# Transformer block with modulation, rotary sink attention, gated projection and feed-forward

A Trainium2 kernel in Tile, and a series of changes to it. Each change is traced through the code, then its result is given.

The first phase walks SEQ: weight chunks arrive by DMA in raw buffers, are split into a high and a low part, and are multiplied in three matmuls per tile, into six long-lived sums banks or into short-lived quarter banks that are added to acc. The entries of LATE are then multiplied by qkv, which finish the last three query chunks, while attention runs in the step loop with the output projection beside it; the feed-forward blocks and the normalisation follow. One Stream object issues weights and modulation chunks in the order of S.q, and S.pump limits how far the copies run ahead of the matmuls. All matmul results share the eight slots of the tag bank in psum. Tile adds the waits between engines and gives out slots, and a few order-only dependencies and pinned instructions fix the order where the schedule needs it.

## The inputs

The reference program's inputs, by name, type and shape:

~~~text
x: float32 [1, 256, 2048]
c: float32 [1, 2048]
positions: int32 [1, 256]
attn_w_qkv: float32 [1, 2048, 3072]
attn_b_qkv: float32 [1, 3072]
attn_sink: float32 [1, 32]
attn_w_o: float32 [1, 2048, 2048]
attn_b_o: float32 [1, 2048]
mlstm_w_in: float32 [0, 2048, 6160]
mlstm_b_in: float32 [0, 6160]
mlstm_norm_w: float32 [0, 2048]
mlstm_w_o: float32 [0, 2048, 2048]
mlstm_b_o: float32 [0, 2048]
mod_w: float32 [1, 2048, 12288]
mod_b: float32 [1, 12288]
mlp_w1: float32 [1, 2048, 8192]
mlp_b1: float32 [1, 8192]
mlp_w2: float32 [1, 8192, 2048]
mlp_b2: float32 [1, 2048]
ln_mix_g: float32 [1, 2048]
ln_mix_b: float32 [1, 2048]
ln_mlp_g: float32 [1, 2048]
ln_mlp_b: float32 [1, 2048]
~~~

## The kernel

This version passes the check below. Parts that the changes do not touch are left out, as marked.

~~~python
import math
from contextlib import ExitStack
import numpy as np
import concourse.bass as bass
import concourse.tile as tile
from concourse import mybir
from concourse._compat import with_exitstack
from concourse.masks import make_identity
F32 = mybir.dt.float32
F32R = mybir.dt.float32r
I32 = mybir.dt.int32
AF = mybir.ActivationFunctionType
OP = mybir.AluOpType
AX = mybir.AxisListType
PSUM = bass.MemoryType.PSUM
D = 2048
S = 256
NT = S // 128
NK = D // 128
QKV = 3072
FF = 8192
DH = 64
NH = 32
ALPHA = 2.0 ** 0.25
LN_EPS = 1e-5
NEG = -1.0e30
BLK = 4
PRE = 2
OUT_AT = 5
X_AT = 11
SLOT_FILL = (1, 1, 1, 1, 1, 1, 1, 2, 2, 2, 2, 2, 2, 2, 2, 2, 2, 2, 2, 2, 1, 0, 0)
MIXG = (1,) * 16
MIXP = tuple(int(k not in (4, 6, 8, 10, 12, 14)) for k in range(16))
FFG = (4, 4, 4, 4)
FFP = (2, 2, 4, 0)
GMP = 1
CORD = [4, 0, 5, 1, 2, 3]
UNITS = [(k, p) for k in range(NK) for p in range(3)]
RAWS = 5
MORE = 3
NHIGH = 5
NLOW = 5
VECS = 2
def mod_chunks():
    out = []
    for which, sizes, prods in (("m", MIXG, MIXP), ("f", FFG, FFP)):
        k0 = 0
        for nk, p in zip(sizes, prods):
            out += [("w" + which, p, k0, i) for i in range(2 * p)]
            out += [("c" + which, n, k, 0) for k in range(k0 + p, k0 + nk) for n in range(2)]
            k0 += nk
    for which, p in (("m", GMP), ("f", 0)):
        out += [("rg" + which, h, i, 0) for h in range(p) for i in range(8)]
        out += [("cg" + which, 0, k, 0) for k in range(8 * p, NK)]
    return {c: i for i, c in enumerate(out)}
MODS = mod_chunks()
SEQ = [(0, [1, 2]), (1, [3]), (2, []), ((0, 3), [4]), ((0, 4), [5]), (3, [6]), (4, [7]), (5, []), ((1, 3), [8]), ((1, 4), [9]), (6, [10]), (7, [11]), (8, [12]), ((2, 3), [13]), (9, [14]), (10, [15]), (11, [])]
XK = {0: 2, 2: 2, 4: 4, 8: 4, 12: 4}
def first_loads():
    out = [("m", 0, 0), ("m", 0, 1)]
    for n, ks in SEQ:
        out.append(("w", n))
        out += [("m", k, i) for k in ks for i in range(2)]
    return out
def first_order():
    cost = dict(gP=1.1, gD=2.37, r=.27, c=.3, a=.16, H=.55, T=.42, S=.42, h=1.0, l=1.18, u=1.37, e=.6, sp=.85, cp=.6)
    ops = {}
    def op(key, eng, after, rank, kind=None):
        ops[key] = eng, cost[kind or key[0]], after, rank
    for k in range(NK):
        g0, g1 = ("g", k, 0), ("g", k, 1)
        if MIXP[k]:
            op(g0, "PE", [("m", k, 0)], 0, "gP")
            op(g1, "PE", [("m", k, 1), g0], 0, "gP")
            op(("r", k), "ACT", [g1], 0)
            op(("c", k), "PE", [("r", k)], 0)
            op(("a", k), "DVE", [("c", k)], 0)
        else:
# ... lines 79 to 84 left out
    halves, last, freed = [], {"e": [("cp", 3)]}, []
    for n, _ in SEQ:
        q = type(n) is tuple
        for x in range(2):
            h, l = ("h", n, x), ("l", n, x)
# ... lines 90 to 97 left out
        for i in range(4):
            ks = range(4 * n[0], 4 * n[0] + 4) if q else [UNITS[4 * n + i][0]]
            after = [("l", n, i % 2 if q else i // 2)] + [("S", k) for k in ks] + last.get(q, [])
            if q and i % 2 == 0:
                after += last.get("e", [])
            op(("u", n, i), "PE", after, 3)
            last[q] = [("u", n, i)]
            if q and i % 2:
                op(("e", n, i // 2), "DVE" if n[0] else "ACT", [("u", n, i)], 1)
                last["e"] = [("e", n, i // 2)]
    for i in range(4):
        op(("sp", i), "PE", [("cp", i - 1)] if i else [("u", SEQ[0][0], 1)], 4)
        op(("cp", i), "ACT", [("sp", i)], 0)
    loads = first_loads()
# ... lines 112 to 114 left out
    while ops:
        while len(land) < len(loads) and slots:
            v = loads[len(land)]
            d = 2.47 * (1 + XK.get(v[1], 0) / 4 * (v[0] == "m" and v[2] == 0 and v[1] > 0))
            at = max(at, slots.pop(0) + 2.6) + d
            land[v] = at + .1
        best = None
        for key, (eng, d, after, rank) in ops.items():
# ... lines 123 to 131 left out
            else:
                if best is None or (round(t, 2), rank, ranks[key]) < best[0]:
                    best = (round(t, 2), rank, ranks[key]), key, t
        _, key, t = best
# ... lines 136 to 142 left out
ORDER_ONLY = mybir.DependencyInfo(mybir.DependencyClass.NoSync, mybir.DependencyReason.DATA)
@with_exitstack
def hybrid_kernel(ctx: ExitStack, tc: tile.TileContext, a, out: bass.AP):
    nc = tc.nc
    cst = ctx.enter_context(tc.tile_pool(name="cst", bufs=1))
    sml = ctx.enter_context(tc.tile_pool(name="sml", bufs=4))
    raws = ctx.enter_context(tc.tile_pool(name="raws", bufs=RAWS))
    whp = ctx.enter_context(tc.tile_pool(name="whp", bufs=NHIGH))
    wlp = ctx.enter_context(tc.tile_pool(name="wlp", bufs=NLOW))
    gen = ctx.enter_context(tc.tile_pool(name="gen", bufs=20))
    psum = ctx.enter_context(tc.tile_pool(name="psum", bufs=8, space=PSUM))
    def bank(name="pa"):
        return psum.tile([128, 512], F32, name=name, tag="bank")
    dram = ctx.enter_context(tc.tile_pool(name="dram", bufs=1, space=bass.MemoryType.DRAM))
    early = ExitStack()
    ctx.push(early.__exit__)
    raws2 = early.enter_context(tc.tile_pool(name="raws2", bufs=MORE))
    more = []
    def g4b(dt=F32):
        if not more:
            early.close()
            more.append(ctx.enter_context(tc.tile_pool(name="gen2", bufs=2 * MORE)))
        return more[0].tile([128, 1024], dt, tag="g4b", name="g4b")
    def g4(dt=F32):
        return gen.tile([128, 1024], dt, tag="g4", name="g4")
    def f32(x):
        return x.bitcast(F32)
    pack = cst.tile([128, 274], F32, name="pack")
# ... lines 171 to 176 left out
    ident = cst.tile([128, 128], F32, name="ident")
# ... lines 178 to 181 left out
    eps = cst.tile([128, 1], F32, name="eps")
    nc.vector.memset(eps, LN_EPS)
    both = cst.tile([128, 2], F32, name="both")
# ... lines 185 to 188 left out
    nsnk = cst.tile([128, NH], F32, name="nsnk")
    nc.vector.tensor_scalar_mul(nsnk, snk, -1.0)
    cact = cst.tile([128, NK], F32, name="cact")
# ... lines 192 to 194 left out
    def masks():
        msk = cst.tile([128, NT, NT * 128], F32, name="msk")
        nc.gpsimd.memset(msk, 0.0)
        nc.gpsimd.affine_select(out=msk[:, 0, 128:], in_=msk[:, 0, 128:], compare_op=OP.is_ge, fill=NEG, base=0,
                                pattern=[[-1, 128]], channel_multiplier=1)
        nc.gpsimd.affine_select(out=msk[:, 1, :128], in_=msk[:, 1, :128], compare_op=OP.is_ge, fill=NEG, base=0,
                                pattern=[[1, 128]], channel_multiplier=-1)
        return msk
    trig = cst.tile([128, 2, 3, NT, 32], F32, name="trig")
    def rotary_tables():
        tmp = g4()
        posf = cst.tile([128, NT], F32, name="posf")
# ... lines 207 to 242 left out
        def split():
            nc.vector.tensor_copy(hl, raw[:, :512])
            nc.vector.tensor_sub(hl[32:32 + m], raw[32:32 + m, :512], f32(hl[32:32 + m]))
            nc.scalar.copy(sel, one)
        def add(ps, c):
            nc.tensor.matmul(ps, sel[:, c * 128:c * 128 + 128], hl, start=False, stop=True)
        return split, add
    def bias_all(src, b):
        for h in range(2):
            nc.gpsimd.dma_start(b[h], src[:, h * 1024:h * 1024 + 1024].partition_broadcast(128))
        return lambda c: b[c // 2][:, (c % 2) * 512:(c % 2) * 512 + 512]
    cb = cst.tile([128, D], F32, name="cb")
    class Stream:
# ... lines 256 to 270 left out
        def plan(self, src, use=None, kept=0):
            self.q.append((src, use, kept))
        def loads(self):
            while len(self.raw) < len(self.q) and self.free:
                if len(self.raw) in self.side:
                    self.side.pop(len(self.raw))()
                self.home.append(self.free.pop(0))
                r = self.home[-1].tile([128, 2048], F32, name="raw")
                nc.sync.dma_start(r, self.q[len(self.raw)][0])
                self.raw.append(r)
        def freed(self, n):
            if self.deep or self.home[n] is raws:
                self.free.append(self.home[n])
        def pinned(self, i):
            if self.pin:
                tc.keep_in_program_order(i)
        def low(self):
            n = len(self.ls)
            r, kept = self.src[n]
            l = (g4, g4b)[kept - 1](F32R) if kept else wlp.tile([128, 1024], F32R, name="wl")
            self.pinned(nc.vector.tensor_sub(l, r, f32(self.hs[n])))
            self.ls.append(l)
            if n % 2:
                self.freed(self.of[n])
        def pump(self, vecs, must=0):
            while len(self.ls) < must or self.at < len(self.q):
                self.loads()
                n = len(self.hs)
                if len(self.ls) < n - 1 and len(self.ls) - self.used < self.nl or len(self.ls) < min(must, n):
                    self.low()
                    continue
                if self.at >= len(self.q) or self.at == self.stop:
                    return
                assert self.at < len(self.raw)
                src, use, kept = self.q[self.at]
                if use is not None:
                    if not vecs and n >= must:
                        return
                    vecs = max(vecs - 1, 0)
                    use(self.raw[self.at])
                    self.at += 1
                    self.freed(self.at - 1)
                    continue
                if n >= must and (n - self.used >= self.nh or kept):
                    return
                if self.at in self.gated:
                    self.gated.pop(self.at)(self.raw[self.at])
                h = (g4, g4b)[kept - 1](F32R) if kept else whp.tile([128, 1024], F32R, name="wh")
                s = self.raw[self.at][:, n % 2 * 1024:n % 2 * 1024 + 1024]
                self.last[n] = nc.scalar.copy(h, s)
                self.pinned(self.last[n])
                self.hs.append(h)
                self.src.append((s, kept))
                self.of.append(self.at)
                self.at += n % 2
        def half(self, at):
            n = len(self.hs)
            h = whp.tile([128, 1024], F32R, name="wh")
# ... lines 329 to 333 left out
        def take(self, at):
            self.q[at][1](self.raw[at])
            self.freed(at)
        def passed(self, loads, chunks):
            self.at, self.im, self.used = loads, chunks, 2 * chunks
        def main(self):
            i = self.im
            self.pump(self.pace, 2 * i + 2)
            self.im += 1
            return self.halves(i)
        def halves(self, i):
            h, l = self.hs[2 * i:2 * i + 2], self.ls[2 * i:2 * i + 2]
            def at(x):
                return lambda k, n=512: x[k * n // 1024][:, k * n % 1024:k * n % 1024 + n]
            return at(h), at(l)
        def done(self, go=True):
            self.used += 1
            if go:
                self.pump(self.pace)
        def vecs(self, n):
            for _ in range(n):
# ... lines 355 to 361 left out
    S = Stream()
    class Mod:
# ... lines 364 to 372 left out
        def plan(self, i):
            S.plan(a["mod"][self.chunks[i]], self.step)
        def quad(self, lhsT, rhs, stop):
            w = self.w
            for j in range(4):
                i = nc.tensor.matmul(self.ps[32 * j:32 * j + 32, :w], lhsT[j] if type(lhsT) is list else lhsT,
                                     rhs[j], start=self.first, stop=stop)
                if j == 0:
                    S.pinned(i)
                    if S.behind and S.prev is not None:
                        tc.add_manual_dep(i.ins, S.prev.name, ORDER_ONLY, reason="behind")
            self.first = False
        def step(self, raw):
            w, kc, i = self.w, self.kc, self.i
            if i == 0:
                self.ps = self.at() if self.at else bank("pm")
            r = raw.rearrange("p (k j n) -> p k j n", k=kc // 2 if self.pairs else kc, j=4)
            self.i += 1
            last = self.i == self.n
            for k in range(kc):
                kt = i * kc + k
                if self.pairs:
                    if k % 2 == 0:
                        cols = [cact[:, kt + j // 2:kt + j // 2 + 1].to_broadcast([128, 32]) for j in range(4)]
                        self.quad(cols, [r[:, k // 2, j] for j in range(4)], last and k == kc - 2)
                else:
                    self.quad(cact[:, kt:kt + 1].to_broadcast([128, 32]), [r[:, k, j] for j in range(4)],
                              last and k == kc - 1)
            if last and not self.at:
                self.out()
        def out(self):
            self.r = sml.tile([128, 256], F32, name="mrow", bufs=1)
            S.pinned(nc.scalar.copy(self.r[:, :self.w], self.ps[:, :self.w]))
    class Col:
        def __init__(self, chunk, dst):
            self.chunk, self.dst = chunk, dst
        def plan(self, i):
            S.plan(a["mod"][self.chunk], self.step)
        def step(self, raw):
            S.pinned(nc.vector.tensor_tensor_reduce(out=raw, in0=raw, in1=cb, scale=1.0, scalar=0.0,
                                                    op0=OP.mult, op1=OP.add, accum_out=self.dst))
    class Group:
        def __init__(self, which, k0, nk, p, mb, dst):
            self.k0, self.nk, self.p, self.mb, self.dst = k0, nk, p, mb, dst
            self.m = Mod([MODS["w" + which, p, k0, i] for i in range(2 * p)], 64 * p) if p else None
            rows = [(self.m, i) for i in range(2 * p)]
            cols = [(Col(MODS["c" + which, n, k, 0], dst[:, n, k:k + 1]), 0)
                    for k in range(k0 + p, k0 + nk) for n in range(2)]
            self.set(rows, cols)
        def set(self, rows, cols):
            self.todo = []
            while rows or cols:
                if rows:
                    self.todo.append(rows.pop(0))
                if cols:
                    self.todo.append(cols.pop(0))
            self.n, self.planned = len(self.todo), 0
        def plan(self, n=1):
            for _ in range(n):
                if self.planned < self.n:
                    m, i = self.todo[self.planned]
                    m.plan(i)
                    self.planned += 1
        def columns(self):
            p, k0 = self.p, self.k0
            if p < self.nk:
                d, b = (v[:, :, k0 + p:k0 + self.nk] for v in (self.dst, self.mb))
                nc.vector.tensor_tensor(d, d, b, op=OP.add)
            if not p:
                return
            r = self.m.r
            pt = bank("pt")
            if self.m.pairs:
                nc.tensor.matmul(pt[:, :2], r[:, :128], both, start=True, stop=True)
# ... lines 447 to 459 left out
        def turned(self):
            self.pt = self.m.ps[:, 128:130]
            S.pinned(nc.tensor.matmul(self.pt, self.m.r[:, :128], both, start=True, stop=True))
        def added(self):
            k = slice(self.k0, self.k0 + 1)
            d, b = self.dst[:, :, k], self.mb[:, :, k]
            v = self.pt.rearrange("p (n k) -> p n k", n=2) if self.p else d
            S.pinned(nc.vector.tensor_tensor(d, v, b, op=OP.add))
    class Gate(Group):
        def __init__(self, which, p, gb):
            self.row = dram.tile([1, D], F32, name="row" + which)
# ... lines 471 to 477 left out
            self.col = cst.tile([128, NK], F32, name="col" + which)
# ... lines 479 to 481 left out
        def rows(self, m, h):
            pt = bank("pt")
            r = sml.tile([128, 256], F32, name="mrow", bufs=1)
            nc.scalar.copy(r, m.ps[:, :256])
# ... lines 486 to 491 left out
        def spread(self, g):
            d, b = self.col[:, 8 * self.p:], self.gb[:, 8 * self.p:]
            nc.vector.tensor_tensor(d, d, b, op=OP.add)
            pt = bank("pt")
            nc.tensor.matmul(pt[:NK, :128], self.col, ident, start=True, stop=True)
            r = sml.tile([NK, 128], F32, name="grow", bufs=1)
            nc.scalar.copy(r, pt[:NK, :128])
            nc.gpsimd.dma_start(self.row.rearrange("o (k n) -> (o k) n", k=NK), r)
            for h in range(2):
                nc.gpsimd.dma_start(g[h], self.row[:, h * 1024:h * 1024 + 1024].partition_broadcast(128))
            return lambda c: g[c // 2][:, (c % 2) * 512:(c % 2) * 512 + 512]
    def groups(which, sizes, prods, mb, dst):
        out, k0 = [], 0
        for nk, p in zip(sizes, prods):
            out.append(Group(which, k0, nk, p, mb, dst))
            k0 += nk
        return out
    modm = cst.tile([128, 2, NK], F32, name="modm")
    modf = cst.tile([128, 2, NK], F32, name="modf")
    m_mix = groups("m", MIXG, MIXP, modmb, modm)
    m_ff = groups("f", FFG, FFP, modfb, modf)
    m_gm = Gate("m", GMP, gateb[:, 0])
    m_gf = Gate("f", 0, gateb[:, 1])
    LATE = [(3, 3), (2, 4), (3, 4), (0, 5), (1, 5), (2, 5), (3, 5)]
    wq = lambda g, p: S.plan(a["wqkv"][12 + (p - 3) * 4 + g])
    FIRST = first_loads()
    for v in FIRST:
        if v[0] == "m":
            if v[1] in XK and v[1] and v[2] == 0:
                S.side[len(S.q)] = lambda k=v[1]: load_x(k)
            m_mix[v[1]].plan()
        elif type(v[1]) is tuple:
            wq(*v[1])
        else:
            S.plan(a["wqkv"][v[1]])
    late = [m_gm, m_ff[0], m_ff[1], m_ff[2]]
    lp = [0]
    def plan_late(n):
        for _ in range(n):
            while lp[0] < len(late) and late[lp[0]].planned == late[lp[0]].n:
                lp[0] += 1
            if lp[0] < len(late):
                late[lp[0]].plan()
    OUTS = [(c, j) for j in range(4) for c in range(4)]
    for n in range(-PRE, OUT_AT + 16):
        plan_late(SLOT_FILL[n + PRE])
        if n == X_AT:
            S.side[len(S.q)] = lambda: load_rows()
        if n + PRE < len(LATE):
            wq(*LATE[n + PRE])
        elif n >= OUT_AT:
            S.plan(a["wo"][OUTS[n - OUT_AT]])
    S.stop = len(S.q)
    W1_FILL = [1, 1, 1, 0, 1, 1, 1, 3, 0, 0, 0, 0, 0, 0, 0, 0]
# ... lines 546 to 554 left out
    NF = FF // 128 // BLK
    for blk in range(BLK):
        for f in range(NF):
            if blk:
                if blk == 1 and f % 2:
                    if f == 1:
                        first_gf = len(S.q)
                    m_gf.plan()
                S.plan(a["w1b"][(blk - 1) * NF + f])
        for c in range(4):
            for kg in range(4):
                if blk == 1 and kg % 2:
                    m_gf.plan()
                if blk == BLK - 1 and c == 3:
                    S.gated[len(S.q)] = lambda raw: gate(raw, g2(3))
                S.plan(a["w2"][blk, c, kg], None, max(kg - 1, 0) if blk == BLK - 1 and c == 3 else 0)
    acc, xts, held, xs = {}, {}, {}, []
    def part(tiles, t, c):
        return tiles[c][:, t * 512:t * 512 + 512]
    def mm3(ps, xh, xl, wh, wl, start, stop):
        S.pinned(nc.tensor.matmul(ps, xh, wh, start=start, stop=False))
        nc.tensor.matmul(ps, xh, wl, start=False, stop=False)
        S.prev = nc.tensor.matmul(ps, xl, wh, start=False, stop=stop).ins
    def load_x(k0):
        nk = XK[k0]
        xt = g4()
        (nc.sync if k0 else nc.scalar).dma_start(xt[:, :nk * 256].rearrange("p (k t) -> p k t", k=nk),
                                                 a["xT"][:, k0:k0 + nk])
        for k in range(nk):
            xts[k0 + k] = xt[:, k * 256:k * 256 + 256]
    def load_rows():
        for c in range(4):
            xs.append(g4())
            nc.sync.dma_start(xs[c].rearrange("p (t n) -> p t n", t=NT), a["x"][:, :, c * 512:c * 512 + 512])
    def part_of(k, x):
        if k // 4 not in held:
            held[k // 4] = g4(F32R), g4(F32R)
        return held[k // 4][x][:, k % 4 * 256:k % 4 * 256 + 256]
    def modulated(x, k):
# ... lines 594 to 596 left out
        elif x == "T":
            full[k] = sml.tile([128, 512], F32, name="xm", tag="t2", bufs=3)[:, :256]
# ... lines 599 to 603 left out
    half = {}
    def evict(c, pss):
        new = c not in acc
        if new:
            acc[c] = (g4b if late_tiles else g4)()
        for t in range(NT):
            bq(pss[t], c)
            add_part(pss[t], t, c, new)
    def banks():
        return [bank() for _ in range(NT)]
    sums = [banks() for _ in range(3)]
    gv = bank("gv")
    for k, m in enumerate(m.m for m in m_mix if m.m is not None):
        m.at = lambda k=k: gv[:, k % 2 * 256:k % 2 * 256 + 256]
    def unit(wh, wl, n, i):
        k, p = UNITS[4 * n + i]
        hh, hl = held[k // 4]
        for t in range(NT):
            s = slice(k % 4 * 256 + t * 128, k % 4 * 256 + t * 128 + 128)
            mm3(sums[p][t], hh[:, s], hl[:, s], wh(i), wl(i), k == 0, False)
        if k == NK - 1:
            evict(CORD[p], sums[p])
    quarter_of = {}
    def quarter(wh, wl, g, p, i):
        hh, hl = held[g]
        t = i // 2
        if i % 2 == 0:
            quarter_of[g, p, t] = bank()
        for k in (i % 2 * 2, i % 2 * 2 + 1):
            s = slice(k * 256 + t * 128, k * 256 + t * 128 + 128)
            mm3(quarter_of[g, p, t], hh[:, s], hl[:, s], wh(k), wl(k), k == 0, k == 3)
    def spread(c):
        if c == 0:
            spread_to.append(bank())
        ps = spread_to[0]
        for k in range(4):
            kt = 4 * c + k
            i = nc.tensor.matmul(ps[:, k * 128:k * 128 + 128], cact[:, kt:kt + 1].to_broadcast([128, 128]), ident,
                                 start=True, stop=True)
            if k == 0:
                S.pinned(i)
    spread_to = []
    late_tiles = []
    def add_part(ps, t, c, new):
        d = acc[c][:, t * 512:t * 512 + 512]
        if new:
            S.pinned(nc.scalar.copy(d, ps))
        else:
            S.pinned(nc.vector.tensor_add(d, d, ps))
    BEGIN = [(3, 3), (2, 4), (0, 5)]
    def qkv(g, p):
        hh, hl = held[g]
        wh, wl = S.main()
        c = CORD[p]
        pss = half.pop(c, None) or banks()
        for k2 in (0, 2):
            for t in range(NT):
                for k in (k2, k2 + 1):
                    s = slice(k * 256 + t * 128, k * 256 + t * 128 + 128)
                    mm3(pss[t], hh[:, s], hl[:, s], wh(k), wl(k), k == 0 and (g, p) in BEGIN, False)
            S.done()
            if k2 == 0:
                yield
        if g < 3:
            half[c] = pss
        else:
            evict(c, pss)
    def run(gen, mid=()):
        next(gen)
        for f in mid:
            f()
        for _ in gen:
            pass
    def idle(n):
        ps = bank()
        for _ in range(n):
            tc.keep_in_program_order(nc.tensor.matmul(
                ps, onesr, onesr[:, None, :].to_broadcast([128, 4, 128]), start=True, stop=True))
# ... lines 682 to 688 left out
    S.loads()
    nth = {n: i for i, (n, _) in enumerate(SEQ)}
    load_of = {v: i for i, v in enumerate(FIRST)}
    for op, *v in first_order():
# ... lines 693 to 705 left out
        elif op in "HTS":
            modulated(op, v[0])
            if op == "S" and v[0] == 1:
                split_bias()
        elif op == "h":
# ... lines 711 to 713 left out
        elif op == "u":
            n, i = v
            w = S.halves(nth[n])
            if type(n) is tuple:
                quarter(*w, *n, i)
            else:
                unit(*w, n, i)
        elif op == "e":
            (g, p), t = v
            if g == 0 and t == 0:
                acc[CORD[p]] = g4()
            add_part(quarter_of.pop((g, p, t)), t, CORD[p], g == 0)
# ... lines 726 to 729 left out
        S.loads()
    S.passed(len(FIRST), len(SEQ))
    S.pin = S.deep = False
    S.pace = VECS
    def rope(c, which):
        A, B = acc[c], (g4b if late_tiles else g4)()
        Av = A.rearrange("p (t h d) -> p t h d", t=NT, h=8)
        Bv = B.rearrange("p (t h d) -> p t h d", t=NT, h=8)
        def tab(n):
            return trig[:, which, n, :, None, :].to_broadcast([128, NT, 8, 32])
# ... lines 740 to 748 left out
    def whole(gen):
        for A in gen:
            pass
        return A
    def heads_T(A):
        out = g4()
        for pr in range(2):
            pt = bank("pt")
            for i in range(2):
                for t in range(NT):
                    c = t * 512 + (pr * 2 + i) * 128
                    nc.tensor.transpose(pt[:, i * 256 + t * 128:i * 256 + t * 128 + 128], A[:, c:c + 128], ident)
            nc.scalar.copy(out[:, pr * 512:pr * 512 + 512], pt)
        return out
    qA, qT, PS, PP, PT, oT, ys = {}, {}, {}, {}, {}, {}, {}
    def scores(n):
        j, t, rp = n // 4, n // 2 % 2, n % 2
        hs = slice((2 * j + rp) * 4, (2 * j + rp) * 4 + 4)
        pss = [bank() for _ in range(2)]
        for i in range(2):
            c = (2 * rp + i) * 256 + t * 128
            for s in range(2):
                h = slice(64 * s, 64 * s + 64)
                nc.tensor.matmul(pss[s][:, i * 256:i * 256 + 256], qT[j][h, c:c + 128],
                                 kT[h, j * 256:j * 256 + 256], start=True, stop=True)
        P = g4()
        nm = sml.tile([128, 4], F32, name="nm")
        for i in range(2):
            for s in range(2):
                r = 2 * s + i
                nc.vector.tensor_tensor_reduce(
                    out=P[:, r * 256:r * 256 + 256], in0=pss[s][:, i * 256:i * 256 + 256], in1=msk[:, t], scale=-1.0,
                    scalar=nsnk[:, hs.start + r:hs.start + r + 1], op0=OP.add, op1=OP.min,
                    accum_out=nm[:, r:r + 1])
        es = sml.tile([128, 4], F32, name="es")
        nc.vector.tensor_add(es, nm, snk[:, hs])
        sm = sml.tile([128, 4], F32, name="sm")
# ... lines 786 to 792 left out
    def normalise(n):
        P, sm, es = PS.pop(n)
        rs = sml.tile([128, 4], F32, name="rs")
        nc.vector.tensor_add(rs, sm, es)
        if n == 15:
            warm = sml.tile([128, 4], F32, name="warm")
# ... lines 799 to 804 left out
    def probs_T(n):
        P = PP.pop(n)
        pT = g4()
        for kt in range(NT):
            pt = bank("pt")
            for r in range(4):
                nc.tensor.transpose(pt[:, r * 128:r * 128 + 128],
# ... lines 812 to 814 left out
    def values(n):
        j, t = n // 4, n // 2 % 2
        if t == 0:
            oT[j] = g4(F32R), g4(F32R)
        oh, ol = (z[:, t * 512:t * 512 + 512] for z in oT[j])
        po = bank()
        for rp in range(2):
            for kt in range(NT):
                for s in range(2):
                    c = kt * 512 + (2 * j + s) * 64
                    nc.tensor.matmul(po[64 * s:64 * s + 64, rp * 256:rp * 256 + 256], acc[5][:, c:c + 64],
                                     PT[n - 1 + rp][:, kt * 512 + s * 256:kt * 512 + s * 256 + 256],
                                     start=kt == 0 and rp == 0, stop=kt == 1 and rp == 1)
        nc.scalar.copy(oh, po)
        return lambda: nc.vector.tensor_sub(ol, po, f32(oh))
    def add_gated(ps, t, c, gt, stats):
        tmp = sml.tile([128, 512], F32, name="tmp", tag="t2", bufs=3)
        z = part(xs, t, c)
        nc.vector.tensor_tensor(tmp, ps, gt(c), op=OP.mult)
        nc.vector.tensor_add(z, z, tmp)
        nc.vector.bn_stats(stats[t][:, c], z)
    def gate(raw, g):
        r = raw.rearrange("p (k n) -> p k n", k=4)
        nc.vector.tensor_tensor(r, r, g[:, None, :].to_broadcast([128, 4, 512]), op=OP.mult)
    def add_whole(ps, t, c, stats):
        z = part(xs, t, c)
        nc.vector.tensor_add(z, z, ps)
        nc.vector.bn_stats(stats[t][:, c], z)
    def norm_scalars(st, mid=None):
        pin = tc.keep_in_program_order if mid else lambda i: i
        mv = sml.tile([128, 2], F32, name="mv")
        pin(nc.vector.bn_aggr(mv, st))
        ve = sml.tile([128, 1], F32, name="ve")
        pin(nc.vector.tensor_scalar_add(ve, mv[:, 1:2], LN_EPS))
        sd = sml.tile([128, 1], F32, name="sd")
        nc.scalar.activation(sd, ve, AF.Sqrt)
        if mid:
            mid(mv)
        r0 = sml.tile([128, 1], F32, name="r0")
        pin(nc.vector.reciprocal(r0, sd))
        q = sml.tile([128, 1], F32, name="qq")
        pin(nc.vector.scalar_tensor_tensor(q, r0, ve, r0, op0=OP.mult, op1=OP.mult))
        pin(nc.vector.tensor_scalar(q, q, -0.5, 1.5, op0=OP.mult, op1=OP.add))
        pin(nc.vector.tensor_mul(r0, r0, q))
        return mv, r0, ve
    sc = []
    def normed(c, t):
        mv, rstd, _ = sc[t]
        z = part(xs, t, c)
        if t and c == 0:
            nm = sml.tile([128, 1], F32, name="nmr")
            nc.vector.scalar_tensor_tensor(nm, mv[:, 0:1], -1.0, rstd, op0=OP.mult, op1=OP.mult)
            sc.append(nm)
        if t:
            tc.keep_in_program_order(nc.scalar.activation(z, z, AF.Identity, scale=rstd, bias=sc[2]))
        else:
            tc.keep_in_program_order(nc.vector.tensor_scalar(z, z, mv[:, 0:1], rstd, op0=OP.subtract, op1=OP.mult))
    def project(c, j):
        pss = [bank() for _ in range(NT)]
        last = j == 3 and c == 3
        wh, wl = S.main()
        oh, ol = oT[j]
        def step(t, rs):
            for r in rs:
                s = slice(t * 512 + r * 128, t * 512 + r * 128 + 128)
                mm3(pss[t], oh[:, s], ol[:, s], wh(r), wl(r), r == 0, r == 3)
        if last:
            for t in range(NT):
                step(t, range(4))
                if t == 0:
                    yield
                else:
                    S.done(False)
                    S.done(False)
                    S.stop, S.behind, S.pin = 0, False, True
                    S.nh, S.nl = 2, 0
                    S.pump(4)
                add_gated(pss[t], t, c, g1, st)
                sc.append(norm_scalars(st[t]))
                normed(0, t)
            S.nl = 2
            S.pump(0, 2 * S.im + 2)
            S.nh, S.nl, S.pin = NHIGH, NLOW, False
            return
        for r in (0, 2):
            for t in range(NT):
                step(t, (r, r + 1))
            S.done()
            if r == 0:
                yield
        for t, ps in enumerate(pss):
            if j == 0 and t == 0:
                ys[c] = g4b()
            y = part(ys, t, c)
            if j == 0:
                nc.vector.tensor_add(y, ps, bo(c))
            elif j < 3:
                nc.vector.tensor_add(y, y, ps)
            else:
                add_gated(ps, t, c, g1, st)
        if j == 2:
            project_0(c)
    def project_0(c):
        for t in range(NT):
            y, z = part(ys, t, c), part(xs, t, c)
            nc.vector.tensor_mul(y, y, g1(c))
            nc.vector.scalar_tensor_tensor(z, z, ALPHA, y, op0=OP.mult, op1=OP.add)
    a2 = cst.tile([128, NK], F32, name="a2")
    b2 = cst.tile([128, NK], F32, name="b2")
    def ff_columns(g):
        m_ff[g].columns()
        s = slice(4 * g, 4 * g + 4)
        scf, shf = modf[:, 0], modf[:, 1]
        nc.vector.tensor_mul(a2[:, s], lnT[:, 0, s], scf[:, s])
        nc.vector.tensor_mul(b2[:, s], lnT[:, 1, s], scf[:, s])
        nc.vector.tensor_add(b2[:, s], b2[:, s], shf[:, s])
    S.nh, S.nl = NHIGH, NLOW
    kA = whole(rope(4, 0))
    run(qkv(*LATE[0]))
    qA[0] = whole(rope(0, 1))
    kT = []
    run(qkv(*LATE[1]), [lambda: kT.append(heads_T(kA))])
    kT = kT[0]
    qT[0] = heads_T(qA[0])
    def mids(n):
        out = []
        if 0 < n <= 16:
            out.append(lambda: probs_T(n - 1))
        if n < 16:
            out.append(lambda: normalise(n))
        return out
    todo = []
    S.behind = True
    for n in range(OUT_AT + 16):
# ... lines 949 to 952 left out
            f()
        todo = []
        if n == 3:
            assert all(h is raws for h in S.home[S.at:]), "an early buffer is still in use"
            late_tiles.append(1)
        w = iter(())
        if n + PRE < len(LATE):
            w = qkv(*LATE[n + PRE])
        elif n >= OUT_AT:
            if n == OUT_AT:
                bo = bias_all(a["bo"], [g4b(), g4b()])
            w = project(*OUTS[n - OUT_AT])
        mid = mids(n)
        if j < 3:
            if i == 1:
                turn = rope(j + 1, 1)
                mid += [lambda: next(turn), lambda: next(turn)]
            if i == 2:
                mid.append(lambda: qA.__setitem__(j + 1, next(turn)))
            if i == 2:
                mid.append(lambda: qT.__setitem__(j + 1, heads_T(qA[j + 1])))
        next(w, None)
        for f in mid:
            f()
        next(w, None)
        if 0 < n <= 16 and n % 2 == 0:
            todo.append(values(n - 1))
        if n == 11:
            g1 = m_gm.spread([g4(), g4()])
            st = [sml.tile([128, 4, 6], F32, name=f"st{t}", bufs=2) for t in range(NT)]
        if n == 17:
            ff_columns(0)
    def ff_input(g):
        both, hf = [g4(F32R), g4(F32R)], g4()
        for kp in range(2):
            pt = bank("pt")
            for i in range(2):
                k = 4 * g + 2 * kp + i
                for t in range(NT):
                    nc.tensor.transpose(pt[:, i * 256 + t * 128:i * 256 + t * 128 + 128],
                                        part(xs, t, k // 4)[:, (k % 4) * 128:(k % 4) * 128 + 128], ident)
            for i in range(2):
                k = 4 * g + 2 * kp + i
                s = slice((2 * kp + i) * 256, (2 * kp + i) * 256 + 256)
# ... lines 997 to 1007 left out
    def ff_in(k):
        return h2[k // 4][k % 4 // 2][:, k % 2 * 512:k % 2 * 512 + 512]
# ... lines 1010 to 1013 left out
    def square_split(ps, ft, n, u, at):
        rl = sml.tile([128, 512], F32, name="rl", tag="t2", bufs=3)
# ... lines 1016 to 1019 left out
        uf = sml.tile([128, 512], F32, name="uf", tag="t2", bufs=3)
# ... lines 1021 to 1023 left out
    def square_halves(ps, ft, u, at):
        v = sml.tile([128, 512], F32, name="rl", tag="t2", bufs=3)
        nc.scalar.activation(v[:, 256:], ps[:, 256:], AF.Identity, bias=b1[:, ft:ft + 1])
        nc.vector.tensor_add(v[:, :256], v[:, 256:], ps[:, :256])
        uf = sml.tile([128, 512], F32, name="uf", tag="t2", bufs=3)[:, :256]
# ... lines 1029 to 1036 left out
    for n, (kg, fq) in enumerate(W1A):
        if n in (1, 4, 9):
            ff_columns((1, 4, 9).index(n) + 1)
        if n in (1, 6, 9):
            h2.append(ff_input(len(h2)))
        wh, wl = S.main()
        for fp in range(2):
            if kg % 2 == 0:
                opened[fq, fp] = bank()
            ps = opened[fq, fp]
            for fi in range(2):
                o = ps[:, fi * 256:fi * 256 + 256]
                for k in range(4):
                    w = (fp * 2 + fi) * 4 + k
                    hb = ff_in(4 * kg + k)
                    hh, hl = hb[:, :256], hb[:, 256:]
                    new, end = kg % 2 == 0 and fi + k == 0, kg % 2 == 1 and fi == 1 and k == 3
                    nc.tensor.matmul(o, wh(w, 128), hh, start=new, stop=False)
                    nc.tensor.matmul(o, wh(w, 128), hl, start=False, stop=False)
                    nc.tensor.matmul(o, wl(w, 128), hh, start=False, stop=end)
            S.done()
            av = uacc[fq][:, fp * 512:fp * 512 + 512]
            if kg == 1:
                i = nc.scalar.copy(av, ps)
                if n in (6, 7):
                    tc.add_manual_dep(i.ins, S.last[2 * S.im + 1].ins.name, ORDER_ONLY, reason="behind")
# ... lines 1063 to 1067 left out
    def ff_hidden(blk):
        nonlocal g2
        us = []
        for f in range(NF):
            ft = blk * NF + f
            if f % 2 == 0:
                us.append(g4(F32R))
            wh, wl = S.main()
            ps = bank()
            for k8 in range(0, NK, 8):
                for k in range(k8, k8 + 8):
                    nc.tensor.matmul(ps, wh(k, 128), ff_in(k), start=k == 0, stop=False)
                for k in range(k8, k8 + 8):
                    nc.tensor.matmul(ps[:, :256], wl(k, 128), ff_in(k)[:, :256], start=False, stop=k == NK - 1)
                S.done()
            square_halves(ps, ft, us[-1], (f % 2) * 256)
            if blk == 2 and f == 1:
                g2 = m_gf.spread([g4b(), g4b()])
        return us
    def ff_mm(ps, us, kg, t, w, start, stop, ks=range(4)):
        wh, wl = w
        for k in ks:
            n = 4 * kg + k
            s = slice((n % 2) * 256 + t * 128, (n % 2) * 256 + t * 128 + 128)
            u = us[n // 2]
            mm3(ps, u[:, :512][:, s], u[:, 512:][:, s], wh(k), wl(k), start and k == 0, stop and k == 3)
    def ff_out(blk, us, c):
        pss = [bank() for _ in range(NT)]
        for kg in range(4):
            w = S.main()
            for k2 in (0, 2):
                for t in range(NT):
                    ff_mm(pss[t], us, kg, t, w, kg == 0, kg == 3, (k2, k2 + 1))
                S.done()
        return pss
    ys = [g4b() for _ in range(4)]
    bf = bias_all(a["b2"], [g4b(), g4b()])
    S.stop = first_gf
    for blk in range(BLK - 1):
        if blk:
            us = ff_hidden(blk)
        for c in range(4):
            if blk == 1:
                gb = [sml.tile([128, 512], F32, name="gb", tag="t2", bufs=3) for _ in range(2)]
# ... lines 1112 to 1130 left out
    st = [sml.tile([128, 4, 6], F32, name=f"st{t}", bufs=2) for t in range(NT)]
    def base(c):
        for t in range(NT):
            y, z = part(ys, t, c), part(xs, t, c)
            nc.vector.tensor_mul(y, y, g2(c))
            nc.vector.tensor_add(z, z, y)
    base(0)
    for c in range(3):
        pss = ff_out(blk, us, c)
        base(c + 1)
        for t, ps in enumerate(pss):
            add_gated(ps, t, c, g2, st)
    ws = [S.main() for _ in range(4)]
    def rows(n, c):
        return gb[n][c // 2][:, (c % 2) * 512:(c % 2) * 512 + 512]
    def store(t, c):
        q = nc.sync if c % 2 else nc.scalar
        q.dma_start(out[t * 128:t * 128 + 128, c * 512:c * 512 + 512], part(xs, t, c))
    for t in range(NT):
        ps = bank()
        for kg in range(4):
            ff_mm(ps, us, kg, t, ws[kg], kg == 0, kg == 3)
        if t:
            end = S.prev.name
            tail = {}
            turn = [sml.tile([128, 512], F32, name="turn", tag="t2", bufs=3)[:, :128] for _ in range(2)]
# ... lines 1157 to 1159 left out
            for c in (0, 1):
                tail[c] = bank()
                i = nc.tensor.matmul(tail[c], ident, part(xs, t, c), start=True, stop=False)
                tc.add_manual_dep(i.ins, end, ORDER_ONLY, reason="behind")
            end = i.ins.name
            warm = bank()
            for k in range(4):
                i = nc.tensor.matmul(warm, us[0][:, :128], ws[0][0](k % 4), start=True, stop=True)
                tc.add_manual_dep(i.ins, end, ORDER_ONLY, reason="behind")
        add_whole(ps, t, 3, st)
        pin = tc.keep_in_program_order
        def centred(c, mv):
            z = part(xs, t, c)
            i = nc.vector.scalar_tensor_tensor(z, z, mv[:, 0:1], rows(0, c), op0=OP.subtract, op1=OP.mult)
            return pin(i) if t else i
        def scaled(c):
            z = part(xs, t, c)
            i = nc.vector.scalar_tensor_tensor(z, z, rstd, rows(1, c), op0=OP.mult, op1=OP.add)
            return pin(i) if t else i
        def turned(mv):
            pin(nc.vector.tensor_scalar(turn[0], ident, mv[:, 0:1], -1.0, op0=OP.mult, op1=OP.mult))
            for c in (0, 1):
                nc.tensor.matmul(tail[c], turn[0], rows(0, c), start=False, stop=c == 0)
# ... lines 1183 to 1194 left out
        sdx = sml.tile([128, 1], F32, name="nmr")
# ... lines 1196 to 1267 left out
def kernel(**inputs):
# ... lines 1269 to 1272 left out
    for name, v in _layout(inputs).items():
        arrays[f"in_{name}"] = v
        aps[name] = nc.dram_tensor(f"in_{name}", v.shape, mybir.dt.from_np(v.dtype), kind="ExternalInput").ap()
    out = nc.dram_tensor("out_0", (S, D), F32, kind="ExternalOutput").ap()
# ... lines 1277 to 1281 left out
~~~

## The check

Each version is built for the chip and then run in the instruction-level simulator with its race detector on. The run must end, and the outputs must be finite and agree with the reference within bounds. A version can fail by a data race (a PSUM bank conflict among them), a semaphore race, a deadlock, NaN or inf, wrong values, a read of memory that it has not written, or a refusal by the build. The simulator fills memory that was never written with NaN and refuses most reads of bytes that still belong to an earlier tile. Tile gives a tile its slot at its first write; tiles of one tag take their slots in the order in which the code first writes them, while other ready work may be reordered; a deadlock over slots is found when the kernel is built.

## Change 1, to the kernel above

~~~diff
--- before.py
+++ after.py
@@ -28,9 +28,9 @@
 PRE = 2
 OUT_AT = 5
 X_AT = 11
-SLOT_FILL = (1, 1, 1, 1, 1, 1, 1, 2, 2, 2, 2, 2, 2, 2, 2, 2, 2, 2, 2, 2, 1, 0, 0)
+SLOT_FILL = (1, 1, 2, 3, 2, 2, 2, 2, 2, 2, 2, 2, 2, 1, 2, 1, 1, 1, 1, 1, 1, 0, 0)
 MIXG = (1,) * 16
-MIXP = tuple(int(k not in (4, 6, 8, 10, 12, 14)) for k in range(16))
+MIXP = tuple(int(k not in (6, 7, 9, 11, 12, 13, 15)) for k in range(16))
 FFG = (4, 4, 4, 4)
 FFP = (2, 2, 4, 0)
 GMP = 1
@@ -512,7 +512,7 @@
     m_ff = groups("f", FFG, FFP, modfb, modf)
     m_gm = Gate("m", GMP, gateb[:, 0])
     m_gf = Gate("f", 0, gateb[:, 1])
-    LATE = [(3, 3), (2, 4), (3, 4), (0, 5), (1, 5), (2, 5), (3, 5)]
+    LATE = [(3, 3), (3, 4), (3, 5)]
     wq = lambda g, p: S.plan(a["wqkv"][12 + (p - 3) * 4 + g])
     FIRST = first_loads()
     for v in FIRST:
@@ -650,7 +650,7 @@
             S.pinned(nc.scalar.copy(d, ps))
         else:
             S.pinned(nc.vector.tensor_add(d, d, ps))
-    BEGIN = [(3, 3), (2, 4), (0, 5)]
+    BEGIN = LATE
     def qkv(g, p):
         hh, hl = held[g]
         wh, wl = S.main()
@@ -971,8 +971,16 @@
                 mid.append(lambda: qA.__setitem__(j + 1, next(turn)))
             if i == 2:
                 mid.append(lambda: qT.__setitem__(j + 1, heads_T(qA[j + 1])))
+        if n + PRE >= len(LATE) and n < OUT_AT:
+            S.pump(1)
+            for f in mid[:1]:
+                f()
+            S.pump(1)
+            for f in mid[1:]:
+                f()
+            S.pump(1)
         next(w, None)
-        for f in mid:
+        for f in mid if n + PRE < len(LATE) or n >= OUT_AT else ():
             f()
         next(w, None)
         if 0 < n <= 16 and n % 2 == 0:
~~~

The change refills SLOT_FILL and MIXP, shortens LATE to three group-3 entries, sets BEGIN to LATE, and adds S.pump calls around mid in steps without a weight load. Two things are to be checked: whether SEQ and LATE together multiply every (g, p) block into acc exactly once, and whether S.at has passed every raws2 buffer when the assert at n == 3 runs.

SEQ still holds five quarters: (0, 3), (0, 4), (1, 3), (1, 4) and (2, 3). LATE adds (3, 3), (3, 4) and (3, 5), so eight of twelve blocks are multiplied. Blocks (2, 4), (0, 5), (1, 5) and (2, 5) are neither planned nor run. CORD sends p = 4 to acc[2], which sums 12 of 16 k tiles. It sends p = 5 to acc[3], where evict finds `new = c not in acc` true and copies a sum of 4 of 16.

RAWS + MORE is 8, and with S.deep False a raws2 buffer is not handed out again, so every raws2 index lies below len(FIRST) + 8. The plan after FIRST, with V for modulation and W for weight, is V W V W V V W V V V. In qkv(*LATE[0]), S.main moves S.at 4 entries on, and the two S.done calls move it to 7 and 9. The assert holds.

rope turns acc[2] and acc[3] into qT[2] and qT[3], so scores for 16 of 32 heads come from truncated queries and the output is wrong.

Verdict: it gives wrong values.

Result: the version gave wrong values.

~~~text
output 0 (1, 256, 2048): relative error 3.551e-02 (under 2e-2 is asked for); farthest at (0, 175, 1785): -7.9829840660095215 for -5.910505771636963
~~~

## Change 2, to the kernel above

This one passes the check and is taken as given; some later changes start from it.

~~~diff
--- before.py
+++ after.py
@@ -971,8 +971,16 @@
                 mid.append(lambda: qA.__setitem__(j + 1, next(turn)))
             if i == 2:
                 mid.append(lambda: qT.__setitem__(j + 1, heads_T(qA[j + 1])))
+        if n + PRE >= len(LATE) and n < OUT_AT:
+            S.pump(1)
+            for f in mid[:1]:
+                f()
+            S.pump(1)
+            for f in mid[1:]:
+                f()
+            S.pump(1)
         next(w, None)
-        for f in mid:
+        for f in mid if n + PRE < len(LATE) or n >= OUT_AT else ():
             f()
         next(w, None)
         if 0 < n <= 16 and n % 2 == 0:
~~~

## Change 3, to the kernel above

~~~diff
--- before.py
+++ after.py
@@ -28,9 +28,9 @@
 PRE = 2
 OUT_AT = 5
 X_AT = 11
-SLOT_FILL = (1, 1, 1, 1, 1, 1, 1, 2, 2, 2, 2, 2, 2, 2, 2, 2, 2, 2, 2, 2, 1, 0, 0)
+SLOT_FILL = (1, 1, 2, 3, 2, 2, 2, 2, 2, 2, 2, 2, 2, 1, 2, 1, 1, 1, 1, 1, 1, 0, 0)
 MIXG = (1,) * 16
-MIXP = tuple(int(k not in (4, 6, 8, 10, 12, 14)) for k in range(16))
+MIXP = tuple(int(k not in (6, 7, 9, 11, 12, 13, 15)) for k in range(16))
 FFG = (4, 4, 4, 4)
 FFP = (2, 2, 4, 0)
 GMP = 1
@@ -54,7 +54,7 @@
         out += [("cg" + which, 0, k, 0) for k in range(8 * p, NK)]
     return {c: i for i, c in enumerate(out)}
 MODS = mod_chunks()
-SEQ = [(0, [1, 2]), (1, [3]), (2, []), ((0, 3), [4]), ((0, 4), [5]), (3, [6]), (4, [7]), (5, []), ((1, 3), [8]), ((1, 4), [9]), (6, [10]), (7, [11]), (8, [12]), ((2, 3), [13]), (9, [14]), (10, [15]), (11, [])]
+SEQ = [(0, []), (1, [1, 2, 3]), (2, []), ((0, 5), []), ((0, 3), []), (3, [4, 5, 6]), ((0, 4), []), (4, [7]), ((1, 4), []), (5, []), ((1, 5), [8]), (6, [9]), ((1, 3), []), (7, [10, 11]), ((2, 5), []), (8, [12]), ((2, 3), []), (9, [13]), ((2, 4), [14]), (10, []), (11, [15])]
 XK = {0: 2, 2: 2, 4: 4, 8: 4, 12: 4}
 def first_loads():
     out = [("m", 0, 0), ("m", 0, 1)]
@@ -512,7 +512,7 @@
     m_ff = groups("f", FFG, FFP, modfb, modf)
     m_gm = Gate("m", GMP, gateb[:, 0])
     m_gf = Gate("f", 0, gateb[:, 1])
-    LATE = [(3, 3), (2, 4), (3, 4), (0, 5), (1, 5), (2, 5), (3, 5)]
+    LATE = [(3, 3), (3, 4), (3, 5)]
     wq = lambda g, p: S.plan(a["wqkv"][12 + (p - 3) * 4 + g])
     FIRST = first_loads()
     for v in FIRST:
~~~

The change reorders SEQ so that more quarters run early, shortens LATE to three group-3 entries, and adjusts SLOT_FILL and MIXP. Two things are to be checked: whether S.at has passed every raws2 buffer at the n == 3 assert in steps where no qkv pumps, and whether the first matmul of qkv into each fresh pair of banks has start set under BEGIN.

The plan after FIRST, with V for modulation and W for weight, is V W V W V V W V V V. In qkv(*LATE[0]), S.main takes four entries, the first S.done takes V V W and the second takes V V, so S.at is len(FIRST) + 9. The eight raw buffers put every raws2 index below len(FIRST) + 8, so the assert holds without pumping in steps 1 and 2.

Every LATE entry has g == 3, so half stays empty and qkv always takes banks(). BEGIN holds (3, 3), (2, 4) and (0, 5); only (3, 3) reaches qkv. For LATE[1], (3, 4), the flag `k == 0 and (g, p) in BEGIN` is False on a fresh bank. The six sums banks, gv and the quarter banks have already used all eight slots.

The Trainium skill's page "PSUM — Partial Sum Buffer" says a matmul without first_mm adds where an earlier matmul left the bit set. This one reads bytes of the slot's earlier tile, which the simulator refuses. A chip would silently add them to acc[2]. Block (3, 5) has the same fault, but runs later.

Verdict: it reads memory that it has not written, or goes out of bounds.

Result: the version read memory that it had not written, or went out of bounds.

~~~text
RuntimeError: Attempt to read data for psum tensor pa_1607 (id: 34) accessed memory that's potentially conflicting with
  - pa_118 (line 155, id: 2)
~~~

## Change 4, on top of change 2

~~~diff
--- before.py
+++ after.py
@@ -28,9 +28,9 @@
 PRE = 2
 OUT_AT = 5
 X_AT = 11
-SLOT_FILL = (1, 1, 1, 1, 1, 1, 1, 2, 2, 2, 2, 2, 2, 2, 2, 2, 2, 2, 2, 2, 1, 0, 0)
+SLOT_FILL = (1, 1, 2, 3, 2, 2, 2, 2, 2, 2, 2, 2, 2, 1, 2, 1, 1, 1, 1, 1, 1, 0, 0)
 MIXG = (1,) * 16
-MIXP = tuple(int(k not in (4, 6, 8, 10, 12, 14)) for k in range(16))
+MIXP = tuple(int(k not in (6, 7, 9, 11, 12, 13, 15)) for k in range(16))
 FFG = (4, 4, 4, 4)
 FFP = (2, 2, 4, 0)
 GMP = 1
@@ -54,7 +54,7 @@
         out += [("cg" + which, 0, k, 0) for k in range(8 * p, NK)]
     return {c: i for i, c in enumerate(out)}
 MODS = mod_chunks()
-SEQ = [(0, [1, 2]), (1, [3]), (2, []), ((0, 3), [4]), ((0, 4), [5]), (3, [6]), (4, [7]), (5, []), ((1, 3), [8]), ((1, 4), [9]), (6, [10]), (7, [11]), (8, [12]), ((2, 3), [13]), (9, [14]), (10, [15]), (11, [])]
+SEQ = [(0, []), (1, [1, 2, 3]), (2, []), ((0, 5), []), ((0, 3), []), (3, [4, 5, 6]), ((0, 4), []), (4, [7]), ((1, 4), []), (5, []), ((1, 5), [8]), (6, [9]), ((1, 3), []), (7, [10, 11]), ((2, 5), []), (8, [12]), ((2, 3), []), (9, [13]), ((2, 4), [14]), (10, []), (11, [15])]
 XK = {0: 2, 2: 2, 4: 4, 8: 4, 12: 4}
 def first_loads():
     out = [("m", 0, 0), ("m", 0, 1)]
@@ -512,7 +512,7 @@
     m_ff = groups("f", FFG, FFP, modfb, modf)
     m_gm = Gate("m", GMP, gateb[:, 0])
     m_gf = Gate("f", 0, gateb[:, 1])
-    LATE = [(3, 3), (2, 4), (3, 4), (0, 5), (1, 5), (2, 5), (3, 5)]
+    LATE = [(3, 3), (3, 4), (3, 5)]
     wq = lambda g, p: S.plan(a["wqkv"][12 + (p - 3) * 4 + g])
     FIRST = first_loads()
     for v in FIRST:
@@ -650,7 +650,7 @@
             S.pinned(nc.scalar.copy(d, ps))
         else:
             S.pinned(nc.vector.tensor_add(d, d, ps))
-    BEGIN = [(3, 3), (2, 4), (0, 5)]
+    BEGIN = []
     def qkv(g, p):
         hh, hl = held[g]
         wh, wl = S.main()
~~~

The change moves more quarters into SEQ, leaves only the group-3 entries in LATE, adjusts SLOT_FILL and MIXP, and empties BEGIN. Two things are to be checked: whether the first matmul of qkv into each new bank overwrites what that bank held, and whether SEQ and LATE together add every (g, p) block to acc exactly once.

qkv passes `k == 0 and (g, p) in BEGIN` as start, and with `BEGIN = []` that is False for every k, t and block. Every LATE entry has g == 3, so half never receives a pair and each call takes two new tiles from banks(). Its 24 mm3 matmuls run without a start. The six sums banks, gv and the quarter banks have already used all eight slots of psum.

The first such block is LATE[0], (3, 3). By the Trainium skill's page "PSUM — Partial Sum Buffer", a first_mm clears the written bits, and without it a matmul adds where a bit is set. The first matmul into the fresh bank therefore reads the earlier tile's bytes in that slot, and the simulator refuses the read. On a chip the stale sum would enter acc[1].

SEQ holds nine quarters, g = 0, 1, 2 in that order for p = 3, 4 and 5, and LATE holds g = 3 for each. The first is copied and the rest are added, so all twelve blocks are covered once. The flag alone breaks the version.

Verdict: it reads memory that it has not written, or goes out of bounds.

Result: the version read memory that it had not written, or went out of bounds.

~~~text
RuntimeError: Attempt to read data for psum tensor pa_1526 (id: 32) accessed memory that's potentially conflicting with
  - pa_1405 (line 155, id: 30)
~~~

## Change 5, on top of change 2

~~~diff
--- before.py
+++ after.py
@@ -54,7 +54,7 @@
         out += [("cg" + which, 0, k, 0) for k in range(8 * p, NK)]
     return {c: i for i, c in enumerate(out)}
 MODS = mod_chunks()
-SEQ = [(0, [1, 2]), (1, [3]), (2, []), ((0, 3), [4]), ((0, 4), [5]), (3, [6]), (4, [7]), (5, []), ((1, 3), [8]), ((1, 4), [9]), (6, [10]), (7, [11]), (8, [12]), ((2, 3), [13]), (9, [14]), (10, [15]), (11, [])]
+SEQ = [(0, []), (1, [1, 2, 3]), (2, []), ((0, 5), []), ((0, 3), []), (3, [4, 5, 6]), ((0, 4), []), (4, [7]), ((1, 4), []), (5, []), ((1, 5), [8]), (6, [9]), ((1, 3), []), (7, [10, 11]), ((2, 5), []), (8, [12]), ((2, 3), []), (9, [13]), ((2, 4), [14]), (10, []), (11, [15])]
 XK = {0: 2, 2: 2, 4: 4, 8: 4, 12: 4}
 def first_loads():
     out = [("m", 0, 0), ("m", 0, 1)]
@@ -512,7 +512,7 @@
     m_ff = groups("f", FFG, FFP, modfb, modf)
     m_gm = Gate("m", GMP, gateb[:, 0])
     m_gf = Gate("f", 0, gateb[:, 1])
-    LATE = [(3, 3), (2, 4), (3, 4), (0, 5), (1, 5), (2, 5), (3, 5)]
+    LATE = [(3, 3), (3, 4), (3, 5)]
     wq = lambda g, p: S.plan(a["wqkv"][12 + (p - 3) * 4 + g])
     FIRST = first_loads()
     for v in FIRST:
@@ -650,7 +650,7 @@
             S.pinned(nc.scalar.copy(d, ps))
         else:
             S.pinned(nc.vector.tensor_add(d, d, ps))
-    BEGIN = [(3, 3), (2, 4), (0, 5)]
+    BEGIN = LATE
     def qkv(g, p):
         hh, hl = held[g]
         wh, wl = S.main()
~~~

The change moves more quarters into SEQ, leaves three group-3 entries in LATE and sets BEGIN to LATE, keeping SLOT_FILL and MIXP. Two things are to be checked: whether SEQ and LATE cover every (g, p) block once with start set on each fresh bank of qkv, and whether the retained SLOT_FILL lets S.at pass every raws2 buffer by the assert at n == 3.

SEQ now lists nine quarters: g = 0, 1, 2 in that order for each of p = 3, 4 and 5. LATE holds g = 3 for each, which makes twelve blocks, each once. Quarter g = 0 creates acc and copies, later ones add, and evict finds c already in acc and adds. With g == 3 throughout, half stays empty and banks() gives fresh tiles. `BEGIN = LATE` makes start True at k == 0 for both t, so nothing of a slot's earlier tile is read.

The plan after FIRST, with V for modulation and W for weight, is V W V W V W V V V V V. In qkv(*LATE[0]), S.main takes V W V W; the first S.done takes V W V, reaching NHIGH = 5 high halves; the second takes V V. S.at is then len(FIRST) + 9, while the eight raw buffers keep every raws2 index below len(FIRST) + 8.

In steps 1 to 4 the branch `n + PRE >= len(LATE) and n < OUT_AT` runs mid[:1] and mid[1:] once, and the later loop gets (). S.main picks its chunk by S.im, which S.pump leaves alone.

Verdict: it passes the check.

Result: the version passed the check.

## Change 6, to the kernel above

~~~diff
--- before.py
+++ after.py
@@ -869,15 +869,16 @@
             tc.keep_in_program_order(nc.scalar.activation(z, z, AF.Identity, scale=rstd, bias=sc[2]))
         else:
             tc.keep_in_program_order(nc.vector.tensor_scalar(z, z, mv[:, 0:1], rstd, op0=OP.subtract, op1=OP.mult))
+    out_of = {}
     def project(c, j):
-        pss = [bank() for _ in range(NT)]
+        pss = out_of[c] = out_of.get(c) or banks()
         last = j == 3 and c == 3
         wh, wl = S.main()
         oh, ol = oT[j]
         def step(t, rs):
             for r in rs:
                 s = slice(t * 512 + r * 128, t * 512 + r * 128 + 128)
-                mm3(pss[t], oh[:, s], ol[:, s], wh(r), wl(r), r == 0, r == 3)
+                mm3(pss[t], oh[:, s], ol[:, s], wh(r), wl(r), j == 0 and r == 0, j == 3 and r == 3)
         if last:
             for t in range(NT):
                 step(t, range(4))
~~~

The change keeps each column's pair of banks in out_of across all j in project, with start only at j == 0 and stop only at j == 3. Two things are to be checked: whether the eight slots of psum still leave banks for scores, probs_T and values, and whether ys and add_gated together count each j's product once.

out_of keeps two banks per column from j == 0 to j == 3, and OUTS runs four columns at j == 0 in steps 5 to 8. Columns 0 to 2 hold six of eight slots. m_ff[0]'s first row, the seventeenth entry of plan_late, follows column 3's weight; the pump after column 1's first half reaches it, and `bank("pm")` takes a seventh. Column 3's pss[0] takes the eighth, so pss[1] waits, with nothing left for scores, probs_T or values.

The seven output banks stay until j == 3. The pm bank stays until its fourth row. Its third row follows the weight of step 10, whose second high half needs `n - self.used` below 5, hence column 3's first S.done. By then S.prev is a matmul into pss[1], and quad orders the row behind it. The matmul waits for a slot, the pm slot for the row, and the row for the matmul.

ys is a second fault: each bank carries earlier products, so j == 0's product is counted four times. The slot circle is found at build, before any value exists.

Verdict: it deadlocks.

Result: the version deadlocked.

~~~text
DeadlockException: Deadlock detected!
Tile wh_2383 (needed by I-2384, InstTensorCopy from kernel.py::320) is waiting for a slot of tag 'wh' (without tag= or offset=, a tile's tag is its name) of pool 'whp' (bufs=5); all of that tag's slots are held by wh_2104, wh_2147, wh_2219, wh_2275, wh_2340.
Tile pa_2370 (needed by I-2377, InstMatmult from kernel.py::575) is waiting for a slot of tag 'bank' of pool 'psum' (bufs=8); all of that tag's slots are held by pa_2030, pa_2031, pa_2133, pa_2134, pa_2261, pa_2262, pa_2369, pm_2154.
Tile g4b_2539 (needed by I-2540, InstTensorTensor from kernel.py::742) is waiting for a slot of tag 'g4b' (without tag= or offset=, a tile's tag is its name) of pool 'gen2' (bufs=6); all of that tag's slots are held by g4b_1990, g4b_2027, g4b_2110, g4b_2225, g4b_2346, g4b_2446.
[cut]
~~~
